# A change to a kernel

A Trainium2 kernel in raw Bass. Each change is traced through the code before it is run; then its result is given, and at the end why.

## The inputs

From the reference program:

~~~python
D_MODEL = 2048
BATCH = 1
SEQ = 256
DEPTH = 2
MEM_TOKENS = 256
EPS = 1e-6
ROPE_THETA = 10000.0
Q_BLOCK = 128
MLA_HEADS = D_MODEL // 256
QK_NOPE_DIM = 128
QK_ROPE_DIM = 64
QK_HEAD_DIM = QK_NOPE_DIM + QK_ROPE_DIM
V_HEAD_DIM = 128
Q_LORA_RANK = D_MODEL // 4
KV_LORA_RANK = D_MODEL // 8
MLA_WIDTH = MLA_HEADS * V_HEAD_DIM
CONV_WIDTH = D_MODEL // 4
CONV_K = 3
MEM_HEADS = 4
MEM_HEAD_DIM = D_MODEL // 16
MEM_WIDTH = MEM_HEADS * MEM_HEAD_DIM
MIX_WIDTH = MLA_WIDTH + CONV_WIDTH + MEM_WIDTH
IN_SPLITS = (Q_LORA_RANK, KV_LORA_RANK, QK_ROPE_DIM, CONV_WIDTH, CONV_WIDTH, CONV_WIDTH, MEM_WIDTH, MIX_WIDTH)
IN_COLS = Q_LORA_RANK + KV_LORA_RANK + QK_ROPE_DIM + 3 * CONV_WIDTH + MEM_WIDTH + MIX_WIDTH
DEPTH_2 = 1
GRID_W = 64
CTX_LEN = 256
N_MIXERS = 3
N_MOD = 6
MLP_HIDDEN = 4 * D_MODEL
NORM_EPS = 1e-6
FNET_GROUPS = 8
FNET_GROUP_DIM = D_MODEL // FNET_GROUPS
HGRN_EXPAND = 128
HGRN_HEADS = D_MODEL // HGRN_EXPAND
HGRN_DK = HGRN_EXPAND
HGRN_CHUNK = 16
def setup_inputs(seed=0):
    out = dict(first_inputs(seed))
    for name, value in second_inputs(seed + 1).items():
        if name != "x":
            out[name + "_2"] = value
    return out
def setup_inputs(seed=0):
    import zlib
    import numpy as np
    out = dict(_drawn_inputs(seed))
    spreads = {}
    factors = {'q_norm_g': 8.0, 'kv_norm_g': 8.0, 'mem_norm_g': 8.0, 'b_mod_2': 6.4, 'norm_g_2': 4.31}
    for name, (base, spread) in spreads.items():
        noise = np.random.default_rng([zlib.crc32(name.encode()), seed]).standard_normal(out[name].shape)
        drawn = base * np.exp(spread * noise) if base else spread * noise
        out[name] = __import__('jax').numpy.asarray(drawn.astype(out[name].dtype))
    for name, factor in factors.items():
        out[name] = (out[name] * factor).astype(out[name].dtype)
    return out
~~~

## The kernel

This version passes the check below. Parts that the changes do not touch are left out, as marked.

~~~python
from contextlib import ExitStack
import concourse.bass as bass
from concourse import mybir
F32 = mybir.dt.float32
F32R = mybir.dt.float32r
I32 = mybir.dt.int32
BF16 = mybir.dt.bfloat16
ALU = mybir.AluOpType
ACT = mybir.ActivationFunctionType
AX_X = mybir.AxisListType.X
P = 128
D = 2048
SEQ = 256
MT = SEQ // P
KT = D // P
DEPTH = 2
HEADS, NOPE, ROPE, VD = 8, 128, 64, 128
QHEAD = NOPE + ROPE
# ... lines 19 to 23 left out
EPS = 1e-6
# ... lines 25 to 45 left out
NG = len(GROUPS)
# ... lines 47 to 49 left out
H_AT = [2 * u for u in UNIT_AT]
# ... lines 51 to 56 left out
FN_H = DEPTH * LH
ML_H = FN_H + 32
END_H = ML_H + 4 * 64
# ... lines 60 to 70 left out
ACT0, DVE0 = act_reads(DEPTH - 1, NG - 1), dve_reads(DEPTH - 1, NG - 1)
DVE1 = DVE0 + 4
BY_TOKEN = (FN_H - 8, ML_H - 8, END_H - 8)
# ... lines 74 to 105 left out
def mod_slots():
# ... lines 107 to 115 left out
    for q in range(2):
        for s in range(64):
            if s % 8 in (2, 3, 5, 6) and (q or s > 8):
                yield ML_H + 64 * q + s
def may_sum(step):
    if step < FN_H:
        s = step % LH
        return 18 <= s < LH - 1 and s not in M3_BUSY and s - 1 not in M3_BUSY and step < BY_TOKEN[0] - 1
    if step < ML_H:
        return step < BY_TOKEN[1] - 1
    return 37 <= (step - ML_H) % 64 <= 44
MOD_LAST = [p[2] for p in MOD_PASS[1:]] + [MOD_UNITS]
GAP_PASS = 2
def pass_of(j):
    return max(c for c, p in enumerate(MOD_PASS) if p[2] <= j)
def mod_plan():
    units, sums, free = {}, {}, -1
    for step in mod_slots():
# ... lines 134 to 136 left out
        if len(units) == MOD_LAST[GAP_PASS]:
            free = ML_H + 8
# ... lines 139 to 143 left out
    return units, sums
MOD_AT, MOD_SUM = mod_plan()
assert len(MOD_AT) == MOD_UNITS and len(MOD_SUM) == len(MOD_PASS) - 1
MOD_END = {c: step for step, c in MOD_SUM.items()}
CV_AT = (4, 5, 9, 10)
# ... lines 149 to 155 stand in the diff
BY_DVE = (slice(768, 1408), slice(1408, D))
PI = 3.1415925
INV_TURN = 0.15915494309189535
ROUNDER = 12582912.0
TURN_PARTS = (6.28125, 0.001934051513671875, 1.255422830581665e-06, 2.430840251310684e-10)
def fourier_tiles(g):
    first = 8 * (g // 4) + g % 4
    return slice(first, first + 5, 4)
# ... lines 164 to 168 left out
def build_program(nc, x, memt, positions, small, w_in, w_uq, w_ukv, w_mk, w_mv, w_o, post_g,
# ... lines 170 to 172 left out
    with ctx:
        origin = nc.sbuf_base + (-nc.sbuf_base) % 64
        def at(name, shape, kb, dt=F32):
            return nc.alloc_sbuf_tensor_at(name, shape, dt, offset=origin + int(kb * 1024))
        def sem(name):
            return ctx.enter_context(nc.semaphore(name))
# ... lines 179 to 184 left out
        X = at("X", [P, MT, D], 112)
        A = 128
# ... lines 187 to 194 left out
        junk = at("junk", [P, D], A, BF16)
# ... lines 196 to 198 left out
        xn = at("xn", [P, MT, D], A + 12)
        csx = at("csx", [P, MT, SEQ], A + 36)
        otok = at("otok", [P, MT, D], A + 12)
# ... lines 202 to 225 left out
        post = at("post", [P, D], A + 44)
# ... lines 227 to 230 left out
        rowb = at("rowb", [P, D], A + 52)
# ... lines 232 to 236 left out
        fin = at("fin", [P, MT, D], A + 36)
        warm = at("warm", [P, SEQ], A + 54, F32R)
        modw = [at(f"modw{i}", [P, 1024], A + 61 + 4 * i) for i in range(MRING)]
        modacc = at("modacc", [P, 1024], A + 73)
        token_dft = at("token_dft", [P, MT, SEQ], A + 32)
# ... lines 242 to 247 stand in the diff
        sel = at("sel", [P, 8], m + 0.53125)
        gs = at("gs", [P, G_CONST], m + 0.5625)
        alike = at("alike", [P, 6 * P], A + 50)
        modT = at("modT", [P, NMOD * KT], m + 0.8125)
        ngs = at("ngs", [P, 4 * KT], m + 1.1875)
# ... lines 253 to 255 left out
        A2 = at("A2", [P, KT], m + 1.6875)
        cv = at("cv", [P, 3 * KT], m + 1.75)
        ropev = at("ropev", [P, 2], m + 1.9375)
        sc = at("sc", [P, 96], m + 1.96875)
        SS, MS, RS = 0, 4, 8
        LS, LM, LR = 12, 16, 20
        NM, RSUM, RINV = 24, 28, 32
# ... lines 263 to 268 stand in the diff
        flat_banks = banks.rearrange("p b n -> p (b n)")
        acc = [flat_banks[:, 1024 * i:1024 * (i + 1)] for i in range(2)]
        M = [banks[:, 4 + i, :] for i in range(4)]
        pair = [flat_banks[:, 1024 * i:1024 * (i + 1)] for i in range(4)]
        MODCOL = 480
        GAP_SUMS = banks[:, 1, 0:32]
        def bank(g):
            return banks[:, g, :]
        raw_in = [sem(f"raw_in{i}") for i in range(RAW)]
        tile_in = [sem(f"tile_in{i}") for i in range(3)]
        keys_copied, keys_scaled, values_scaled = map(sem, ("keys_copied", "keys_scaled", "values_scaled"))
        second_in = [sem(f"second_in{i}") for i in range(2)]
        third_in, second_hi, second_lo, warm_set = map(sem, ("third_in", "second_hi", "second_lo", "warm_set"))
        hi_ready, lo_ready, half_used = sem("hi_ready"), sem("lo_ready"), sem("half_used")
        acc_act, acc_dve = sem("acc_act"), sem("acc_dve")
        ident_in, small_in, post_in = map(sem, ("ident_in", "small_in", "post_in"))
        x_in = [sem(f"x_in{i}") for i in range(MT)]
        mem_in = [sem(f"mem_in{i}") for i in range(4)]
        memr_in = [sem(f"memr_in{i}") for i in range(2)]
        vec_in, rope_in, c_in, dft_in = map(sem, ("vec_in", "rope_in", "c_in", "dft_in"))
        ones_set, pow_set = sem("ones_set"), sem("pow_set")
        rope_step, ang_ready, sin_ready, c_exp, cv_step = map(sem, ("rope_step", "ang_ready", "sin_ready", "c_exp", "cv_step"))
        sq_step, pool_step = sem("sq_step"), sem("pool_step")
        mem_sq, mem_add, mem_sum, mem_ss, mem_rstd, mem_rot, mem_T, mem_row, mem_hi, mem_lo = map(sem, (
            "mem_sq", "mem_add", "mem_sum", "mem_ss", "mem_rstd", "mem_rot", "mem_T", "mem_row", "mem_hi", "mem_lo"))
        x_ss, x_rstd, x_xn, x_T, x_hi, x_lo = map(sem, ("x_ss", "x_rstd", "x_xn", "x_T", "x_hi", "x_lo"))
        LN = ("ss", "rstd", "norm", "T", "hi", "lo")
        lat = [{n: sem(f"{w}_{n}") for n in LN} for w in ("q", "kv")]
        rope_hi, rope_lo = sem("rope_hi"), sem("rope_lo")
        kpe_T, swap_in, rope_prod, rope_out, conv_step = map(sem, ("kpe_T", "swap_in", "rope_prod", "rope_out", "conv_step"))
        S_ready, mx_ready, nm_ready, exp_ready, inv_ready, P_ready, PT_done, PT_out, PV_done, o_out = map(sem, (
            "S_ready", "mx_ready", "nm_ready", "exp_ready", "inv_ready", "P_ready", "PT_done", "PT_out", "PV_done", "o_out"))
        g_tanh, y_val, y_hi, y_lo = map(sem, ("g_tanh", "y_val", "y_hi", "y_lo"))
        row_sq, o_ms, o_rstd, x_new, x_ms = map(sem, ("row_sq", "o_ms", "o_rstd", "x_new", "x_ms"))
        mod_in = [sem(f"mod_in{i}") for i in range(MRING)]
        mod_used, mod_T, mod_out = map(sem, ("mod_used", "mod_T", "mod_out"))
        r_ready, r_T, rows_ready, rows_out = map(sem, ("r_ready", "r_T", "rows_ready", "rows_out"))
        row_in = [sem(f"row_in{i}") for i in range(2)]
        token_done, row_out, x_part = map(sem, ("token_done", "row_out", "x_part"))
        csx_ready, ab_ps, ab_out, ab_val, ab_two, f_ps, f_pq, f_mix, f_hi, f_lo = map(sem, (
            "csx_ready", "ab_ps", "ab_out", "ab_val", "ab_two", "f_ps", "f_pq", "f_mix", "f_hi", "f_lo"))
        x2_xn, x2_T, x2_val, x2_hi, x2_lo = map(sem, ("x2_xn", "x2_T", "x2_val", "x2_hi", "x2_lo"))
        x_copied, x_sum, conv_in, conv_out = map(sem, ("x_copied", "x_sum", "conv_in", "conv_out"))
        sel_set, cv_T, cv_ready, a2_ready = map(sem, ("sel_set", "cv_T", "cv_ready", "a2_ready"))
        x2_T0, x2_T1, x2_hi0, x2_lo0 = map(sem, ("x2_T0", "x2_T1", "x2_hi0", "x2_lo0"))
        first_hi, first_lo = sem("first_hi"), sem("first_lo")
# ... lines 315 to 321 stand in the diff
            if u >= RAW:
                sp.wait_ge(half_used, 2 * (u - RAW) + 2)
            sp.dma_start(dst, src).then_inc(raw_in[u % RAW], 16)
        def loaded(step):
            u = step // 2
            return (third_in, 16) if step == 4 else (raw_in[u % RAW], 16 * (u // RAW + 1))
# ... lines 328 to 335 left out
        def hi_part(step, n):
            for i, s in enumerate(BY_TOKEN):
# ... lines 338 to 340 left out
        def split_hi(act, step):
# ... lines 342 to 344 left out
            if step >= HIR:
                act.wait_ge(half_used, free_after(step))
            nc.scalar.activation(hi_part(step, n), raw[u % RAW][:, (step % 2) * n:(step % 2) * n + n],
                                 ACT.Copy).then_inc(hi_ready, 1)
        def split_lo(dve, step):
            u, n = step // 2, half_of(step)
            dve.wait_ge(hi_ready, step + 1)
            part = slice((step % 2) * n, (step % 2) * n + n)
            nc.vector.tensor_tensor(wlo[u % RAW][:, part], raw[u % RAW][:, part],
                                    hi_part(step, n).bitcast(F32), ALU.subtract).then_inc(lo_ready, 1)
# ... lines 355 to 361 left out
        def fm_half(step, ps, act_in, cols, k0, nk, first, last, width, only=None):
# ... lines 363 to 372 left out
        def tm_half(step, ps, act_in, k0, nk, first, last, width, tokens=range(MT)):
# ... lines 374 to 386 left out
        def pair_of(o, hi, lo, k, narrow_first, first, last):
# ... lines 388 to 400 left out
        def pair_half(step, b0, k0, nk, first, last, only=None):
# ... lines 402 to 427 left out
        def mod(i):
            return modT[:, i * KT:(i + 1) * KT]
        def ng(i):
            return ngs[:, i * KT:(i + 1) * KT]
# ... lines 432 to 559 left out
        def _(act):
            def square(t, n):
                nc.scalar.activation(junk[:, :], X[:, t, :], ACT.Square, scale=D ** -0.5,
                                     accum_out=sc[:, SS + 2 + t:SS + 3 + t]).then_inc(sq_step, 1)
                act.wait_ge(sq_step, n)
            def row_square(tile, n, t):
                q = junk[:, t * 512 + 1024 * (n % 2):(t + 1) * 512 + 1024 * (n % 2)]
                nc.scalar.activation(q, tile, ACT.Square, scale=D ** -0.5,
                                     accum_out=sc[:, PS + PN * t + n:PS + PN * t + n + 1]).then_inc(row_sq, 1)
# ... lines 569 to 571 left out
            def x_squares(stage, t):
                for c in range(2):
                    act.wait_ge(x_new, 2 + 4 * stage + 2 * t + c + 1)
                    nc.scalar.activation(junk[:, 1024 * c:1024 * (c + 1)], X[:, t, 1024 * c:1024 * (c + 1)], ACT.Square, scale=D ** -0.5,
                                         accum_out=sc[:, XP + XN * t + c:XP + XN * t + c + 1]).then_inc(x_part, 1)
                act.wait_ge(x_part, 4 * stage + 2 * t + 2)
# ... lines 578 to 582 left out
            def round_mem(l, f):
# ... lines 584 to 589 left out
                nc.scalar.activation(memh[:, f % 8, :], mem_tile(l, f), ACT.Copy,
                                     scale=gs[:, KT + f:KT + f + 1]).then_inc(mem_hi, 1)
# ... lines 592 to 623 left out
            def ended(act, l, g):
# ... lines 625 to 628 left out
                if name == "mem":
                    for t in range(MT):
                        factor = sc[:, RS + t:RS + t + 1] if l else 1.0
                        w = nc.scalar.activation(mv[:, t, :], a[:, t * 512:(t + 1) * 512], ACT.Copy, scale=factor)
                    w.then_inc(acc_act, 1)
                if name in ("qlat", "kvlat"):
                    w, n = (0, QL) if name == "qlat" else (1, KVL)
                    for t in range(MT):
                        i = nc.scalar.activation(sqlat[:, t, 0:n], a[:, t * 512:t * 512 + n], ACT.Square, scale=n ** -0.5,
                                                 accum_out=sc[:, LS + 2 * w + t:LS + 2 * w + t + 1])
# ... lines 639 to 683 left out
            for l in range(DEPTH):
                base = l * LH
                for s in range(LH):
# ... lines 687 to 723 left out
                    if l == 0 and s == MSCALE_AT:
                        act.wait_ge(mem_rstd, 1)
                        act.wait_ge(acc_act, act_reads(0, 0))
# ... lines 727 to 729 left out
                    if l == 0 and s == MROW_AT + 1:
                        act.wait_ge(mem_T, 1)
                        nc.scalar.activation(mrow[:, :], M[1][:, 0:SEQ], ACT.Copy).then_inc(mem_row, 1)
                    for t in range(MT):
                        if s == X_SQ_AT[l][t]:
                            if l == 0:
                                act.wait_ge(x_in[t], 16)
                            else:
                                act.wait_ge(x_new, 2 * l - 1 + t)
# ... lines 739 to 741 left out
                    for h in range(NH):
                        b = h % 2
                        if s == QK_AT[h]:
                            act.wait_ge(nm_ready, l * NH + h + 1)
                            scale = float(QHEAD if h < HEADS else P) ** -0.5
                            for t in range(MT):
                                w = nc.scalar.activation(prob[:, b, t, :], M[b][:, t * SEQ:(t + 1) * SEQ], ACT.Exp, scale=scale,
                                                         bias=sc[:, NM + 2 * b + t:NM + 2 * b + t + 1],
                                                         accum_out=sc[:, RSUM + 2 * b + t:RSUM + 2 * b + t + 1])
                            w.then_inc(exp_ready, 1)
                        if s == QK_AT[h] + PT_LAG:
                            act.wait_ge(PT_done, l * NH + h + 1)
                            nc.scalar.activation(flat(probT[:, :, :]), M[2], ACT.Copy).then_inc(PT_out, 1)
                        if s == QK_AT[h] + PV_LAG:
                            act.wait_ge(PV_done, l * NH + h + 1)
                            nc.scalar.activation(O[:, h if h < HEADS else h + CT, :], M[3][:, 0:SEQ], ACT.Copy).then_inc(o_out, 1)
# ... lines 758 to 761 left out
                    if X_T_AT[l] <= s < X_T_AT[l] + KT // 2:
                        for f in (2 * (s - X_T_AT[l]), 2 * (s - X_T_AT[l]) + 1):
                            act.wait_ge(x_T, l * KT + f + 1)
                            nc.scalar.activation(Hhi[:, f, :], M[f % 4][:, 0:SEQ], ACT.Copy,
                                                 scale=gs[:, f:f + 1]).then_inc(x_hi, 1)
# ... lines 767 to 780 left out
                    if l == DEPTH - 1 and s == GATE_ROW[2]:
                        act.wait_ge(r_T, 1)
                        nc.scalar.activation(rows[0][:, :], M[0][0:KT, 0:P], ACT.Copy).then_inc(rows_ready, 1)
# ... lines 784 to 786 left out
                    for i in range(8):
                        g = G_OF["gate"] + i
                        if s == H_AT[g + 1] + 1:
                            act.wait_ge(acc_dve, dve_reads(l, g))
                            nc.scalar.activation(xhalf[acc_of(g)][:, :, :], gate[:, i % 2 * 2:i % 2 * 2 + 2, :], ACT.Tanh, scale=0.5).then_inc(g_tanh, 1)
                    for i in range(4):
                        if s == H_AT[G_OF["gate"] + 2 * i + 2] + 2:
                            act.wait_ge(y_val, l * 4 + i + 1)
                            part = GATE_PART[i]
                            nc.scalar.activation(Yhi[:, 4 * part:4 * part + 4, :], gate[:, :, :], ACT.Copy).then_inc(y_hi, 1)
                    for h in range(NH):
                        b = h % 2
                        if s == QK_AT[h] + 1:
                            act.wait_ge(inv_ready, l * NH + h + 1)
                            for t in range(MT):
                                w = nc.scalar.activation(prob[:, b, t, :], prob[:, b, t, :], ACT.Copy,
                                                         scale=sc[:, RINV + 2 * b + t:RINV + 2 * b + t + 1])
                            w.then_inc(P_ready, 1)
            for t in range(MT):
                token_end(0, t)
                row_square(acc[acc_of(NG - 1)][:, t * 512:(t + 1) * 512], 3, t)
                x_squares(0, t)
            for s in range(AHEAD):
                split_hi(act, FN_H + s)
            act.wait_ge(row_sq, 2 * 4 * DEPTH)
            act.sem_inc(acc_act, 1)
            for g in range(KT // 2):
                act.wait_ge(ab_ps, g + 1)
                for f in (2 * g, 2 * g + 1):
                    w = nc.scalar.activation(AB[:, f, :], bank(g)[:, f % 2 * SEQ:(f % 2 + 1) * SEQ], ACT.Copy, scale=A1[:, f:f + 1])
                w.then_inc(ab_out, 1)
            for g in range(KT // 2 + 2):
                if g in (4, 8):
                    split_hi(act, FN_H + AHEAD + g // 8)
                if g >= 2:
                    act.wait_ge(f_mix, g - 1)
                    nc.scalar.activation(Hhi[:, fourier_tiles(g - 2), :], mix[:, g % 2, :, :], ACT.Copy).then_inc(f_hi, 1)
# ... lines 824 to 832 stand in the diff
                    row_squares([acc[n % 2][:, t * 512:(t + 1) * 512] for t in range(MT)], n)
                    act.wait_ge(row_sq, 2 * (4 * DEPTH + n) + 2)
                    act.sem_inc(acc_act, 1)
# ... lines 836 to 843 stand in the diff
            act.sem_inc(acc_act, 1)
            def x2_value(p):
                act.wait_ge(x2_T, p)
                if p >= 2:
                    act.wait_ge(x2_lo, p - 1)
                for f in (2 * p, 2 * p + 1):
                    nc.scalar.activation(vtmp[:, f % 4, :], x2_place(f), ACT.Identity, scale=A2[:, f:f + 1],
                                         bias=modT[:, 3 * KT + f:3 * KT + f + 1]).then_inc(x2_val, 1)
            def x2_round(p):
                act.wait_ge(x2_val, 2 * p + 2)
                nc.scalar.activation(Hhi[:, 2 * p:2 * p + 2, :], vtmp[:, 2 * p % 4:2 * p % 4 + 2, :], ACT.Copy).then_inc(x2_hi, 1)
            act.wait_ge(a2_ready, 1)
            for f, turned, rounded in ((0, x2_T0, x2_hi0), (1, x2_T1, x2_hi)):
                act.wait_ge(turned, 1)
                nc.scalar.activation(vtmp[:, f, :], x2_place(f), ACT.Identity, scale=A2[:, f:f + 1],
                                     bias=modT[:, 3 * KT + f:3 * KT + f + 1]).then_inc(x2_val, 1)
                act.wait_ge(x2_val, f + 1)
                nc.scalar.activation(Hhi[:, f, :], vtmp[:, f, :], ACT.Copy).then_inc(rounded, 1)
            for p in range(1, AHEAD):
                x2_value(p)
                if p == 1:
                    split_hi(act, ML_H + 2)
                x2_round(p)
            def whole_squares(j):
                act.wait_ge(acc_dve, DVE1 + 12 + j + 1)
                row_squares([otok[:, t, j * 512:(j + 1) * 512] for t in range(MT)], j)
            for q in range(4):
                base = ML_H + 64 * q
                for s in range(64):
# ... lines 873 to 879 left out
                    if s in (8, 16, 24, 32):
                        j = s // 8 - 1
                        act.wait_ge(half_used, base + s)
                        nc.scalar.activation(cross[:, :, :], banks[:, 4 * (j % 2):4 * (j % 2) + 4, SEQ:], ACT.Copy).then_inc(m_cross, 1)
                        act.wait_ge(m_sq, 4 * q + j + 1)
                        nc.scalar.activation(Yhi[:, 4 * j:4 * j + 4, :], sqr[:, :, :], ACT.Copy).then_inc(m_hi, 1)
                    if q == 2 and s == 40:
                        act.wait_ge(r_T, 2)
                        nc.scalar.activation(rows[1][:, :], M[3][0:KT, 0:P], ACT.Copy).then_inc(rows_ready, 1)
                        write_row(1)
                    if q == 2 and s == 43:
                        spread_row(1)
                    if q == 3 and s in (41, 49, 61):
                        whole_squares((s - 41) // 8)
            for t in range(MT):
# ... lines 895 to 905 stand in the diff
            def tt(o, a, b, op):
                return nc.vector.tensor_tensor(o, a, b, op)
            def step(ins, n):
                ins.then_inc(rope_step, 1)
                dve.wait_ge(rope_step, n)
            n_rope = 5 + len(TURN_PARTS)
            def angles(part_of):
                if part_of == 0:
# ... lines 914 to 916 left out
                    step(nc.vector.tensor_scalar(cosT[:, :], sinT[:, :], INV_TURN, ROUNDER, ALU.mult, ALU.add), 3)
                    step(nc.vector.tensor_scalar(cosT[:, :], cosT[:, :], ROUNDER, None, ALU.subtract), 4)
                    return
                for i, part in enumerate(TURN_PARTS):
                    step(nc.vector.scalar_tensor_tensor(sinT[:, :], cosT[:, :], -part, sinT[:, :], ALU.mult, ALU.add), 5 + i)
# ... lines 922 to 927 left out
            def residual(n):
                for t in range(MT):
                    nc.vector.scalar_tensor_tensor(X[:, t, :], otok[:, t, :], sc[:, OR + t:OR + t + 1], X[:, t, :],
                                                   ALU.mult, ALU.add).then_inc(x_new, 1)
                dve.wait_ge(x_new, 2 * n + 2)
            def token_residual(stage, t, a, gain):
                dve.wait_ge(row_sq, 2 * (4 * (DEPTH + stage) - 1) + t + 1)
                nc.vector.tensor_reduce(sc[:, OM + t:OM + t + 1], sc[:, PS + PN * t:PS + PN * t + PN], AX_X, ALU.add).then_inc(o_ms, 1)
                tt(otok[:, t, 1536:], a[:, t * 512:(t + 1) * 512], gain[:, 1536:], ALU.mult).then_inc(row_out, 1)
                dve.wait_ge(row_out, 2 * stage + t + 1)
                dve.wait_ge(o_rstd, DEPTH - 1 + 2 * stage + t + 1)
                for c in (slice(0, D // 2), slice(D // 2, D)):
                    nc.vector.scalar_tensor_tensor(X[:, t, c], otok[:, t, c], sc[:, OR + t:OR + t + 1], X[:, t, c],
                                                   ALU.mult, ALU.add).then_inc(x_new, 1)
# ... lines 942 to 951 stand in the diff
                    dve.wait_ge(row_sq, squared + t + 1)
                    w = tt(otok[:, t, n * 512:(n + 1) * 512], a[:, t * 512:(t + 1) * 512], gain[:, n * 512:(n + 1) * 512], ALU.mult)
                return w
            def row_sums():
                return nc.vector.tensor_reduce(sc[:, OM:OM + 2], sc[:, PS:PS + MT * PN].rearrange("p (t n) -> p t n", t=MT), AX_X, ALU.add)
            def mod_unit(at_step):
# ... lines 958 to 969 left out
                else:
                    dve.wait_ge(mod_used, j)
                    nc.vector.scalar_tensor_tensor(modacc[:, :], modw[j % MRING][:, :], co, modacc[:, :],
                                                   ALU.mult, ALU.add).then_inc(mod_used, 1)
            def mod_added(at_step):
                if at_step - 1 in MOD_SUM:
                    c = MOD_SUM[at_step - 1]
                    mods_added(c, M[3][:, MODCOL:MODCOL + 8 * MOD_PASS[c][1]])
            def mods_added(c, sums):
                col, groups, _ = MOD_PASS[c]
                dve.wait_ge(mod_T, c + 1)
                cols = modT[:, col // P:col // P + 8 * groups].rearrange("p (e t) -> p e t", e=groups)
                tt(cols, sums.rearrange("p (t e) -> p e t", e=groups), cols, ALU.add).then_inc(mod_out, 1)
# ... lines 983 to 997 left out
            def wo_ended(l, i):
                dve.wait_ge(post_in, 16 * l + 16)
                scaled_rows(acc[acc_of(G_OF["wo"] + i)], post, i, 2 * (4 * l + i)).then_inc(acc_dve, 1)
            def gate_ended(l, i, part_of):
# ... lines 1002 to 1006 left out
                if part_of == 0:
                    if i >= 2:
                        dve.wait_ge(y_lo, l * 4 + i // 2)
                    tt(two, halves_of(g), xhalf[acc_of(g)][:, :, :], ALU.add).then_inc(acc_dve, 1)
                if part_of == 1:
                    dve.wait_ge(g_tanh, 8 * l + i + 1)
                    nc.vector.scalar_tensor_tensor(two, xhalf[acc_of(g)][:, :, :], 1.0, two, ALU.add, ALU.mult).then_inc(x_sum, 1)
# ... lines 1014 to 1031 left out
            def ended(l, g):
# ... lines 1033 to 1035 left out
                if g in DVE_READS and name != "mem":
                    dve.wait_ge(half_used, l * LH + H_AT[g + 1])
                if name == "uq":
                    dve.wait_ge(swap_in, 5 * l + i + 2)
                    o = qpe[:, i, :]
                    tt(o, a[:, 512:768], cosT[:, :], ALU.mult).then_inc(acc_dve, 1)
                    tt(swap[:, :], swap[:, :], sinT[:, :], ALU.mult).then_inc(rope_prod, 1)
                    dve.wait_ge(rope_prod, 5 * l + i + 2)
                    tt(o, o, swap[:, :], ALU.add).then_inc(rope_out, 1)
# ... lines 1045 to 1089 left out
            for l in range(DEPTH):
                base = l * LH
                for s in range(LH):
# ... lines 1093 to 1129 left out
                    for h in range(NH):
# ... lines 1131 to 1139 left out
                        if s == QK_AT[h] + 1:
                            dve.wait_ge(exp_ready, n)
                            nc.vector.reciprocal(sc[:, RINV + 2 * b:RINV + 2 * b + 2], sc[:, RSUM + 2 * b:RSUM + 2 * b + 2]).then_inc(inv_ready, 1)
# ... lines 1143 to 1148 left out
                    if l == 0 and s in MADD_AT:
# ... lines 1150 to 1153 left out
                        tt(flat(msq[:, 0:4, :]), flat(msq[:, 0:4, :]), flat(msq[:, 4 * i:4 * i + 4, :]), ALU.add).then_inc(mem_add, 1)
                        if i == 3:
                            for n, half in ((3, 2), (4, 1)):
                                dve.wait_ge(mem_add, n)
                                tt(flat(msq[:, 0:half, :]), flat(msq[:, 0:half, :]), flat(msq[:, half:2 * half, :]), ALU.add).then_inc(mem_add, 1)
                    if l == 0 and s == MSUM_AT:
                        dve.wait_ge(mem_sum, 1)
                        nc.vector.tensor_scalar(sc[:, SS:SS + 2], M[0][:, 0:2], 1.0 / D, None, ALU.mult).then_inc(mem_ss, 1)
# ... lines 1162 to 1167 left out
                    if s == MK_END:
                        if l == 0:
                            dve.wait_ge(keys_copied, 1)
                            dve.sem_inc(acc_dve, 1)
                        else:
                            dve.wait_ge(half_used, base + s)
                            tt(mkT[:, :, :], acc[0].rearrange("p (t n) -> p t n", n=SEQ),
                               mrow[:, :].unsqueeze(1).broadcast_to([P, MH, SEQ]), ALU.mult).then_inc(acc_dve, 1)
# ... lines 1176 to 1179 left out
                    for t in range(MT):
                        if s == X_N_AT[l][t]:
                            dve.wait_ge(x_rstd, l + 1)
                            nc.vector.tensor_scalar(xn[:, t, :], X[:, t, :], sc[:, RS + 2 + t:RS + 3 + t], None, ALU.mult).then_inc(x_xn, 1)
# ... lines 1184 to 1207 left out
                    if l == DEPTH - 1 and s == GATE_ROW[0]:
                        dve.wait_ge(mod_out, 2)
                        tt(R[:, 0:KT], mod(2), ng(1), ALU.mult).then_inc(r_ready, 1)
                        nc.vector.scalar_tensor_tensor(A1[:, :], mod(1), 1.0, ng(0), ALU.add, ALU.mult)
                        nc.vector.tensor_scalar(S1[:, :], mod(0), float(SEQ), None, ALU.mult)
# ... lines 1213 to 1216 left out
            dve.wait_ge(acc_dve, DVE0 - 1)
            dve.wait_ge(dft_in, 48)
            for t in range(MT):
                token_residual(0, t, acc[acc_of(NG - 1)], post)
                token_norm(0, t)
                nc.vector.tensor_scalar(csx[:, t, :], token_dft[:, t, :], sc[:, RS + 2 + t:RS + 3 + t], None, ALU.mult).then_inc(csx_ready, 1)
            dve.wait_ge(row_out, 2)
            dve.sem_inc(acc_dve, 1)
            def feature_halves(g):
                dve.wait_ge(ab_val, g + 1)
                of = fourier_tiles(g).start
                tt(UV[:, of, :], AB[:, 2 * g, :], AB[:, 2 * g + 1, :], ALU.add)
                tt(UV[:, of + 4, :], AB[:, 2 * g, :], AB[:, 2 * g + 1, :], ALU.subtract).then_inc(ab_two, 1)
            def mixed(g):
# ... lines 1231 to 1235 left out
                even, odd = both[:, :, 1:P], both[:, :, P + 1:]
                nc.vector.tensor_copy(both_out[:, :, 0:P + 1:P], both[:, :, 0:P + 1:P])
                tt(both_out[:, :, 1:P], even, odd, ALU.subtract)
                tt(both_out[:, :, SEQ - 1:P:-1], even, odd, ALU.add).then_inc(f_mix, 1)
            def mixed_rest(g):
# ... lines 1241 to 1246 stand in the diff
                feature_halves(g)
                if g in (5, 6):
                    mixed(g - 5)
            for g in (2, 3):
                mixed_rest(g - 2)
                mixed(g)
            for g in (2, 4, 6):
                mixed_rest(g)
                mixed_rest(g + 1)
                split_lo(dve, FN_H + 2 + g // 2 - 1)
# ... lines 1257 to 1259 left out
            for s in range(32):
                mod_added(FN_H + s)
                if FN_H + s + AHEAD < ML_H and s >= 2:
                    split_lo(dve, FN_H + s + AHEAD)
                mod_step(FN_H + s)
                if s and s % 8 == 0:
                    i = s // 8 - 1
# ... lines 1267 to 1283 stand in the diff
                tt(Hlo[:, 2 * p:2 * p + 2, :], vtmp[:, 2 * p % 4:2 * p % 4 + 2, :], Hhi[:, 2 * p:2 * p + 2, :].bitcast(F32),
                   ALU.subtract).then_inc(x2_lo, 1)
# ... lines 1286 to 1291 stand in the diff
                    split_lo(dve, ML_H + 2)
            def final_gain(j):
                if j == 0:
                    dve.wait_ge(row_in[1], 16)
                dve.wait_ge(acc_dve, DVE1 + 12 + j + 1)
                for t in range(MT):
                    c = slice(j * 512, (j + 1) * 512)
                    w = tt(fin[:, t, c], otok[:, t, c], rowb[:, c], ALU.mult)
                w.then_inc(fin_step, 1)
            for q in range(4):
                base = ML_H + 64 * q
                for s in range(65 if q < 3 else 64):
                    if s < 64:
                        mod_added(base + s)
                    if s < 64 and base + s + AHEAD < END_H:
                        split_lo(dve, base + s + AHEAD)
# ... lines 1308 to 1311 left out
                    if q == 2 and s == 2:
                        dve.wait_ge(mod_out, 4)
                        tt(R[:, KT:], mod(5), ng(3), ALU.mult).then_inc(r_ready, 1)
                    if q == 3 and s in (42, 50, 61):
                        final_gain((s - 42) // 8 if s < 61 else 2)
                    if s in (8, 16, 24, 32):
# ... lines 1318 to 1320 left out
                        tt(pre[:, :, :], banks[:, 4 * (j % 2):4 * (j % 2) + 4, 0:SEQ], cross[:, :, :], ALU.add).then_inc(m_pre, 1)
# ... lines 1322 to 1327 left out
                    if s in (40, 48, 56, 64):
                        j = s // 8 - 5
                        dve.wait_ge(half_used, base + s)
                        part = otok[:, :, j * 512:(j + 1) * 512]
                        mine = pair[j].rearrange("p (t n) -> p t n", t=MT)
                        if q == 0:
                            nc.vector.tensor_copy(part, mine).then_inc(acc_dve, 1)
                        else:
                            dve.wait_ge(acc_dve, DVE1 + 4 * q)
                            tt(part, mine, part, ALU.add).then_inc(acc_dve, 1)
            dve.wait_ge(acc_dve, DVE1 + 12)
            dve.wait_ge(fin_step, 3)
            last = slice(3 * 512, D)
            for t in range(MT):
                if t == 0:
                    dve.wait_ge(token_done, 3)
                else:
                    dve.wait_ge(half_used, END_H)
                tt(otok[:, t, last], pair[3][:, t * 512:(t + 1) * 512], otok[:, t, last], ALU.add).then_inc(row_out, 1)
                dve.wait_ge(row_out, 4 + t + 1)
                tt(fin[:, t, last], otok[:, t, last], rowb[:, last], ALU.mult).then_inc(fin_step, 1)
                dve.wait_ge(row_sq, 2 * (4 * DEPTH + 4 + 3) + t + 1)
                nc.vector.tensor_reduce(sc[:, OM + t:OM + t + 1], sc[:, PS + PN * t:PS + PN * t + PN], AX_X, ALU.add).then_inc(o_ms, 1)
                dve.wait_ge(fin_step, 3 + t + 1)
                dve.wait_ge(o_rstd, DEPTH - 1 + 4 + t + 1)
                for c in (BY_DVE if t else LAST):
                    nc.vector.scalar_tensor_tensor(X[:, t, c], fin[:, t, c], sc[:, OR + t:OR + t + 1], X[:, t, c],
                                                   ALU.mult, ALU.add).then_inc(x_new, 1)
        @block.tensor
        def _(pe):
# ... lines 1358 to 1394 left out
            def mod_sums(c, sums):
                groups = MOD_PASS[c][1]
                pe.wait_ge(mod_used, MOD_LAST[c])
                pe.wait_ge(sel_set, 1)
                own = sel[:, 0:4] if groups == 4 else sel[:, 4:6]
                for t in range(8):
                    i = mm(sums[:, groups * t:groups * (t + 1)], modacc[:, t * P:(t + 1) * P], own, True, True)
                i.then_inc(mod_T, 1)
            for l in range(DEPTH):
                base = l * LH
                for s in range(LH if l + 1 < DEPTH else LH - 8):
# ... lines 1406 to 1513 left out
                    first, last = s == H_AT[g], s == H_AT[g + 1] - 1
# ... lines 1515 to 1517 left out
                    if name == "mem":
# ... lines 1519 to 1523 left out
                        if step < 2:
                            first_tile(2 * step)
                            first_tile(2 * step + 1).then_inc(half_used, 1)
                            continue
                        if step == 2:
                            second_tile(0)
                            second_tile(1).then_inc(half_used, 1)
# ... lines 1531 to 1537 left out
                        w.then_inc(half_used, 1)
                        continue
                    if first and g == 1:
                        pe.wait_ge(acc_dve, dve_reads(l, 0))
                    if first and g > 1:
                        of = max(g - 2, 0)
                        if of in ACT_READS:
                            pe.wait_ge(acc_act, act_reads(l, of))
                        if of and of in DVE_READS:
                            pe.wait_ge(acc_dve, dve_reads(l, of))
# ... lines 1548 to 1565 left out
                    w.then_inc(half_used, 1)
            def by_token(stage, ps, act_in):
                for t in range(MT):
                    for i in range(8):
                        step = BY_TOKEN[stage] + i
                        if t == 0:
                            if stage == 0:
                                pe.wait_ge(y_lo, (DEPTH - 1) * 4 + GATE_PART.index(i // 2) + 1)
                            pe.wait_ge(lo_ready, step + 1)
                        w = tm_half(step, ps, act_in, 2 * i, 2, i == 0, i == 7, 512, [t])
                        if t:
                            w.then_inc(half_used, 1)
                        elif i == 7:
                            w.then_inc(token_done, 1)
            pe.wait_ge(acc_act, act_reads(DEPTH - 1, NG - 3))
            pe.wait_ge(acc_dve, dve_reads(DEPTH - 1, NG - 3))
            by_token(0, acc[acc_of(NG - 1)], (Yhi, Ylo))
            even, odd = slice(0, P + 1), slice(P + 1, SEQ)
            pe.wait_ge(acc_dve, DVE0 - 1)
            pe.wait_ge(rows_ready, 1)
            sums_read(FN_H)
            for t in range(MT):
                pe.wait_ge(csx_ready, t + 1)
                for g in (0, 1, 4, 5, 6, 7, 2, 3) if t == 0 else range(KT // 2):
                    if t == 0 and g in (2, 3):
                        pe.wait_ge(row_out, g - 1)
                    for j in range(2):
                        f = 2 * g + j
                        o = bank(g)[:, j * SEQ:(j + 1) * SEQ]
                        rows_of = X[:, t, f * P:(f + 1) * P]
# ... lines 1596 to 1598 left out
            for g in range(KT // 2):
                pe.wait_ge(ab_two, g + 1)
                for j in range(2):
                    o = bank(g)[:, j * SEQ:(j + 1) * SEQ]
# ... lines 1603 to 1605 left out
            for s in range(24):
                n = s // 8
                step = FN_H + s
                if step in MOD_SUM:
                    pe.wait_ge(f_pq, KT // 2)
                    mod_sums(MOD_SUM[step], M[3][:, MODCOL:])
                if s % 8 == 0:
                    if n < 2:
                        pe.wait_ge(f_pq, 2 * n + 2)
                    else:
                        pe.wait_ge(acc_act, ACT0 + n - 1)
                        pe.wait_ge(acc_dve, DVE0 + n - 1)
                if s < 8:
                    pe.wait_ge(f_lo, 4 * (s // 4) + 2 * (s % 2) + 2)
                pe.wait_ge(lo_ready, step + 1)
                tm_half(step, acc[n % 2], (Hhi, Hlo), 2 * (s % 8), 2, s % 8 == 0, s % 8 == 7, 512).then_inc(half_used, 1)
            def x2_tile(f, t):
                return nc.tensor.transpose(x2_place(f)[:, t * P:(t + 1) * P], xn[:, t, f * P:(f + 1) * P], ident[:, :])
            pe.wait_ge(acc_act, ACT0 + 2)
# ... lines 1625 to 1635 stand in the diff
            x2_tile(0, 1).then_inc(x2_T0, 1)
            for f in range(2, 8):
                if f == 4:
                    pe.wait_ge(x2_xn, 4)
                w = x2_tile(f, 1)
# ... lines 1641 to 1644 left out
            for q in range(4):
                for s in range(64 if q < 3 else 56):
                    n = s // 8
                    step = ML_H + 64 * q + s
                    if step in MOD_SUM:
                        pe.wait_ge(m_pre, 4 * q + 4)
                        mod_sums(MOD_SUM[step], M[3][:, MODCOL:])
                    if q == 2 and s == 38:
                        pe.wait_ge(m_pre, 4 * q + 4)
                        pe.wait_ge(r_ready, 2)
                        nc.tensor.transpose(M[3][0:KT, 0:P], R[:, KT:], ident[:, :]).then_inc(r_T, 1)
                    if s % 8 == 0:
                        if n < 2:
                            if q:
                                pe.wait_ge(acc_dve, DVE1 + 4 * (q - 1) + 2 * n + 2)
# ... lines 1660 to 1675 left out
                    if n < 4:
                        if step == ML_H:
# ... lines 1678 to 1685 left out
                    w.then_inc(half_used, 1)
                    if q == 0 and s < 4:
                        pe.wait_ge(x2_xn, 2 + len(XN_PART))
# ... lines 1689 to 1691 left out
                                w = x2_tile(f, t)
                        w.then_inc(x2_T, 1)
            pe.wait_ge(m_pre, 16)
            by_token(2, pair[3], (Yhi, Ylo))
            pe.wait_ge(acc_dve, DVE1 + 12 + 1)
# ... lines 1697 to 1703 stand in the diff
    import numpy as np
    import concourse.bacc as bacc
    from concourse.bass_utils import run_bass_kernel_spmd
    a = {k: np.asarray(v) for k, v in inputs.items()}
    def fm(v):
        return np.ascontiguousarray(np.moveaxis(v.reshape(*v.shape[:-1], -1, P), -1, -2))
    pad = np.zeros((DEPTH, P, G_CONST - C_CONV - 3 * CT), np.float32)
    conv = np.moveaxis(a["conv_w"].reshape(DEPTH, 3, CT, P), (1, 2, 3), (3, 2, 1)).reshape(DEPTH, P, 3 * CT)
# ... lines 1712 to 1719 left out
    uq = a["w_uq"].reshape(DEPTH, QL, HEADS // 2, 2, QHEAD)
    uq = np.concatenate([uq[..., :NOPE].reshape(DEPTH, QL, HEADS // 2, 2 * NOPE),
                         uq[..., NOPE:].reshape(DEPTH, QL, HEADS // 2, 2 * ROPE)], axis=3).reshape(DEPTH, QL, HEADS * QHEAD)
# ... lines 1723 to 1734 left out
    out = nc.dram_tensor("out_0", [SEQ, D], F32, kind="ExternalOutput").ap()
# ... lines 1736 to 1738 left out
~~~

## The check

Each version is built for the chip and then run in the instruction-level simulator with its race detector on. The run must end, and the outputs must be finite and agree with the reference within bounds. A version can fail by a data race, a semaphore race, a deadlock, NaN or inf, wrong values, a read of memory that it has not written, or a refusal by the build. The simulator fills memory that was never written with NaN and refuses most reads of bytes that still belong to an earlier tile. The race detector takes semaphore waits and drains, with what follows from them, as order. Queue order serves between TensorE's matmuls and transposes, except in the row-tile case below; on another engine it does not order a compute instruction's write after an earlier compute instruction's read, whatever the distance. It also counts as data races, when nothing orders them, two engines on one PSUM bank and 32-partition quadrant, reads included; two matmuls from different row tiles of one tiling mode into one bank and quadrant; and two Pool instructions in which different Q7 cores both read or both write the same 16 partitions, the cores being counted from each operand's start partition. A wait on an engine's compute instruction covers its earlier compute instructions. Most reads of SBUF or PSUM bytes last written under another tensor's name are refused, padding included.

## Change 1, to the kernel above

~~~diff
--- before.py
+++ after.py
@@ -149,7 +149,7 @@
 ANG_AT = (6, 8, 12, 15)
 GATE_ROW = (114, 116, 118, 121)
 assert MOD_END[1] < LH + GATE_ROW[0] and max(step for step, j in MOD_AT.items() if j < MOD_LAST[GAP_PASS]) < BY_TOKEN[1]
-IDLE = 17
+IDLE = 6
 XN_PART = (slice(0, 512), slice(512, 1024), slice(1024, D))
 LAST = (slice(0, D // 2), slice(D // 2, 3 * D // 4), slice(3 * D // 4, D))
 BY_PE = (slice(0, 512), slice(512, 768))
@@ -242,6 +242,7 @@
         feature_dft = at("feature_dft", [P, 2, SEQ], A + 34)
         early = [at(f"early{i}", [P, 4, 1024], kb, F32R) for i, kb in enumerate((0, 32, 0))]
         m = A + 77
+        dotted = at("dotted", [P, 3 * 512], 48)
         diag = at("diag", [P, P], A + 52)
         ident = at("ident", [P, P], m)
         ones = at("ones", [P, 8], m + 0.5)
@@ -263,6 +264,7 @@
         OM, OR = 46, 48
         POW, EPSC, MX = 50, 52, 54
         PS, PN, XP, XN = 64, 5, 80, 3
+        OO, XO = 88, 92
         cvx = at("cvx", [P, 96], m + 2.34375)
         assert origin + (m + 2.71875) * 1024 <= nc.sbuf_top
         banks = ctx.enter_context(nc.psum_tensor("banks", [P, 8, 512], F32))
@@ -315,7 +317,7 @@
         mem_first = [sem(f"mem_first{i}") for i in range(3)]
         m_cross, m_pre, m_sq, m_hi, m_lo = map(sem, ("m_cross", "m_pre", "m_sq", "m_hi", "m_lo"))
         fin_step, stored = sem("fin_step"), sem("stored")
-        row_diag, row_summed, row_left = sem("row_diag"), sem("row_summed"), sem("row_left")
+        row_done, row_summed, new_ms = sem("row_done"), sem("row_summed"), sem("new_ms")
         def flat(ap):
             return ap.rearrange("p h n -> p (h n)")
         def load_unit(sp, u, dst, src):
@@ -824,9 +826,15 @@
                 if g < KT // 2:
                     act.wait_ge(f_ps, g + 1)
                     nc.scalar.activation(flat(pq[:, g % 2, :, :]), bank(g), ACT.Copy).then_inc(f_pq, 1)
+            def out_square(c, i):
+                nc.scalar.activation(junk[:, c], otok[:, 1, c], ACT.Square, scale=D ** -0.5,
+                                     accum_out=sc[:, OO + i:OO + i + 1]).then_inc(row_done, 1)
             for s in range(32):
                 if FN_H + s + AHEAD < ML_H and s >= 2:
                     split_hi(act, FN_H + s + AHEAD)
+                if s == 27:
+                    act.wait_ge(acc_dve, DVE0 + 3)
+                    out_square(slice(0, 1536), 0)
                 if s and s % 8 == 0:
                     n = s // 8 - 1
                     act.wait_ge(half_used, FN_H + s)
@@ -836,8 +844,11 @@
             for t in range(MT):
                 token_end(1, t)
                 row_square(acc[1][:, t * 512:(t + 1) * 512], 3, t)
-                x_squares(1, t)
-                if t == 0:
+                if t:
+                    act.wait_ge(row_out, 4)
+                    out_square(slice(1536, D), 1)
+                else:
+                    x_squares(1, t)
                     split_hi(act, ML_H)
                     split_hi(act, ML_H + 1)
             act.wait_ge(row_sq, 2 * 4 * (DEPTH + 1))
@@ -895,11 +906,11 @@
                 act.wait_ge(row_out, 4 + t + 1)
                 row_square(otok[:, t, 1536:], 3, t)
             act.wait_ge(o_rstd, DEPTH - 1 + 4 + 2)
-            nc.scalar.activation(diag[:, :], ident[:, :], ACT.Copy, scale=sc[:, OR + 1:OR + 2]).then_inc(row_diag, 1)
+            nc.scalar.activation(diag[:, :], ident[:, :], ACT.Copy, scale=sc[:, OR + 1:OR + 2]).then_inc(row_done, 1)
             for i, c in enumerate(BY_PE):
                 act.wait_ge(row_summed, i + 1)
-                nc.scalar.activation(X[:, 1, c], bank(i)[:, 0:c.stop - c.start], ACT.Copy).then_inc(row_left, 1)
-                act.wait_ge(row_left, i + 1)
+                nc.scalar.activation(X[:, 1, c], bank(i)[:, 0:c.stop - c.start], ACT.Copy).then_inc(row_done, 1)
+                act.wait_ge(row_done, 3 + i + 1)
                 act.dma_start(out[P:2 * P, c], X[:, 1, c]).then_inc(stored, 16)
         @block.vector
         def _(dve):
@@ -942,10 +953,6 @@
             def token_norm(stage, t):
                 dve.wait_ge(x_part, 4 * stage + 2 * t + 2)
                 nc.vector.tensor_reduce(sc[:, MS + 2 + t:MS + 3 + t], sc[:, XP + XN * t:XP + XN * t + XN], AX_X, ALU.add).then_inc(x_ms, 1)
-                if stage == 1 and t == MT - 1:
-                    mods_added(GAP_PASS, GAP_SUMS)
-                    dve.wait_ge(mod_out, GAP_PASS + 1)
-                    nc.vector.scalar_tensor_tensor(A2[:, :], mod(4), 1.0, ng(2), ALU.add, ALU.mult).then_inc(a2_ready, 1)
                 dve.wait_ge(x_rstd, DEPTH + 2 * stage + t + 1)
             def scaled_rows(a, gain, n, squared):
                 for t in range(MT):
@@ -1241,6 +1248,13 @@
                 dve.wait_ge(f_hi, g + 1)
                 two = fourier_tiles(g)
                 tt(Hlo[:, two, :], mix[:, g % 2, :, :], Hhi[:, two, :].bitcast(F32), ALU.subtract).then_inc(f_lo, 1)
+            def out_products(c, i):
+                nc.vector.scalar_tensor_tensor(dotted[:, 0:c.stop - c.start], otok[:, 1, c], 2.0 / D, X[:, 1, c], ALU.mult, ALU.mult,
+                                               accum_out=sc[:, XO + i:XO + i + 1]).then_inc(new_ms, 1)
+            def new_x(c):
+                return nc.vector.scalar_tensor_tensor(X[:, 1, c], otok[:, 1, c], sc[:, OR + 1:OR + 2], X[:, 1, c], ALU.mult, ALU.add)
+            def scaled_x(t, c):
+                nc.vector.tensor_scalar(xn[:, t, c], X[:, t, c], sc[:, RS + 2 + t:RS + 3 + t], None, ALU.mult).then_inc(x2_xn, 1)
             split_lo(dve, FN_H)
             split_lo(dve, FN_H + 1)
             for g in range(KT // 2):
@@ -1267,17 +1281,45 @@
                     if i == 0:
                         dve.wait_ge(row_in[0], 16)
                     scaled_rows(acc[i % 2], rowb, i, 2 * (4 * DEPTH + i)).then_inc(acc_dve, 1)
+                if s == 26:
+                    dve.wait_ge(acc_dve, DVE0 + 3)
+                    out_products(slice(0, 1536), 0)
             dve.wait_ge(acc_dve, DVE0 + 3)
-            for t in range(MT):
-                if t:
-                    split_lo(dve, ML_H)
-                token_residual(1, t, acc[1], rowb)
-                if t:
-                    split_lo(dve, ML_H + 1)
-                token_norm(1, t)
-                for c in XN_PART if t else (slice(0, D // 2), slice(D // 2, D)):
-                    nc.vector.tensor_scalar(xn[:, t, c], X[:, t, c], sc[:, RS + 2 + t:RS + 3 + t], None, ALU.mult).then_inc(x2_xn, 1)
+            token_residual(1, 0, acc[1], rowb)
+            token_norm(1, 0)
+            for c in (slice(0, D // 2), slice(D // 2, D)):
+                scaled_x(0, c)
+            split_lo(dve, ML_H)
+            last = slice(1536, D)
+            dve.wait_ge(row_sq, 2 * (4 * (DEPTH + 1) - 1) + 2)
+            nc.vector.tensor_reduce(sc[:, OM + 1:OM + 2], sc[:, PS + PN:PS + 2 * PN], AX_X, ALU.add).then_inc(o_ms, 1)
+            tt(otok[:, 1, last], acc[1][:, 512:1024], rowb[:, last], ALU.mult).then_inc(row_out, 1)
             dve.wait_ge(row_out, 4)
+            out_products(last, 1)
+            dve.wait_ge(new_ms, 2)
+            dve.wait_ge(row_done, 2)
+            pair_of = sc[:, OO:OO + 8].rearrange("p (w n) -> p w n", w=2)
+            nc.vector.tensor_reduce(pair_of[:, :, 2], pair_of[:, :, 0:2], AX_X, ALU.add).then_inc(new_ms, 1)
+            dve.wait_ge(new_ms, 3)
+            dve.wait_ge(o_rstd, DEPTH - 1 + 4)
+            factor, ms = sc[:, OR + 1:OR + 2], sc[:, MS + 3:MS + 4]
+            nc.vector.scalar_tensor_tensor(sc[:, OO + 3:OO + 4], sc[:, OO + 2:OO + 3], factor, sc[:, XO + 2:XO + 3],
+                                           ALU.mult, ALU.add).then_inc(new_ms, 1)
+            dve.wait_ge(new_ms, 4)
+            nc.vector.scalar_tensor_tensor(ms, sc[:, OO + 3:OO + 4], factor, ms, ALU.mult, ALU.add).then_inc(new_ms, 1)
+            dve.wait_ge(new_ms, 5)
+            nc.vector.tensor_scalar(ms, ms, EPS, None, ALU.max).then_inc(x_ms, 1)
+            new_x(XN_PART[0]).then_inc(x_new, 1)
+            dve.wait_ge(x_rstd, DEPTH + 4)
+            dve.wait_ge(x_new, 9)
+            scaled_x(1, XN_PART[0])
+            mods_added(GAP_PASS, GAP_SUMS)
+            dve.wait_ge(mod_out, GAP_PASS + 1)
+            nc.vector.scalar_tensor_tensor(A2[:, :], mod(4), 1.0, ng(2), ALU.add, ALU.mult).then_inc(a2_ready, 1)
+            new_x(XN_PART[1]).then_inc(new_ms, 1)
+            dve.wait_ge(new_ms, 6)
+            scaled_x(1, XN_PART[1])
+            new_x(slice(1024, 1536)).then_inc(new_ms, 1)
             dve.sem_inc(acc_dve, 1)
             def x2_rest(p):
                 dve.wait_ge(x2_hi, p + 1)
@@ -1286,6 +1328,12 @@
             for f, rounded, left in ((0, x2_hi0, x2_lo0), (1, x2_hi, x2_lo)):
                 dve.wait_ge(rounded, 1)
                 tt(Hlo[:, f, :], vtmp[:, f, :], Hhi[:, f, :].bitcast(F32), ALU.subtract).then_inc(left, 1)
+                if f == 0:
+                    new_x(slice(1536, D)).then_inc(x_new, 1)
+                    dve.wait_ge(x_new, 10)
+                    dve.wait_ge(new_ms, 7)
+                    scaled_x(1, XN_PART[2])
+                    split_lo(dve, ML_H + 1)
             for p in range(1, AHEAD):
                 x2_rest(p)
                 if p == 1:
@@ -1625,11 +1673,11 @@
             pe.wait_ge(acc_dve, DVE0 + 2)
             by_token(1, acc[1], (Hhi, Hlo))
             pe.wait_ge(acc_dve, DVE0 + 3)
+            pe.wait_ge(acc_act, ACT0 + 3)
+            mod_sums(GAP_PASS, GAP_SUMS)
             pe.wait_ge(x2_xn, 1)
             for f in range(8):
                 x2_tile(f, 0)
-            pe.wait_ge(acc_act, ACT0 + 3)
-            mod_sums(GAP_PASS, GAP_SUMS)
             for i in range(IDLE):
                 mm(banks[:, 2 * (i % 2), :], Hhi[:, 0, 0:P], Hhi[:, 0:2, :], True, True)
             pe.wait_ge(x2_xn, 3)
@@ -1697,7 +1745,7 @@
             for i, c in enumerate(BY_PE):
                 mm(bank(i)[:, 0:c.stop - c.start], ident[:, :], X[:, 1, c], True, False)
             pe.wait_ge(fin_step, 3)
-            pe.wait_ge(row_diag, 1)
+            pe.wait_ge(row_done, 3)
             for i, c in enumerate(BY_PE):
                 mm(bank(i)[:, 0:c.stop - c.start], diag[:, :], fin[:, 1, c], False, True).then_inc(row_summed, 1)
 def kernel(**inputs):
~~~

### Trace

1. Hunks in order.
- `IDLE` goes from 17 to 6: filler matmuls into banks 0 and 2.
- `dotted`, [P, 1536] F32, is placed at 48 to 54 KiB.
- `OO, XO = 88, 92` name columns of `sc`.
- `row_diag`, `row_left` become `row_done`, `new_ms`; the semaphore count is unchanged.
- ACT gains `out_square` at s == 27 and after `row_out` 4; `x_squares(1, 1)` goes.
- The tail uses `row_done` values 3, 4, 5.
- `token_norm` loses the mod and A2 block.
- DVE gains `out_products`, `new_x`, `scaled_x`, a product at s == 26, and an unrolled token 1; its last X quarter and `split_lo(dve, ML_H + 1)` sit after `x2_lo0`.
- PE does `mod_sums(GAP_PASS, GAP_SUMS)` before the token-0 transposes and waits `row_done` 3 at the end.

2. Columns of `sc`. The tile is 96 wide. PS covers 64..73 and XP 80..85; the new slice `OO:OO + 8` is 88..95. It ends at m + 2.34375 KiB, where `cvx` begins. As "p (w n)" with w=2, the reduce writes columns 90 and 94 from 88..89 and 92..93. Each is written first: 88, 89 by ACT (`row_done` 2), 92, 93 by DVE (`new_ms` 2). Hidden users of 88..95 cannot be seen.

3. Arithmetic. The new row is X + f·o with o = `otok`. Its mean square is old + f·(2/D)Σox + f²·Σo²/D. Column OO+3 is OO2·f + XO2, and `ms` becomes OO3·f + ms. Is `ms` (MS+3) the old value? `token_norm(0, 1)` wrote it from squares of X after the stage-0 residual; no printed line changes X[:,1] or MS+3 until stage 1. That sum takes all three XP columns, exactly as the stage-1 sum did, so whatever the third column contributes is kept. ACT's square has scale D**-0.5, giving Σo²/D. `junk` is bf16 but the accumulator goes to fp32 `sc`. The form agrees.

4. Can ACT or DVE block in the loop? `acc_dve` is DVE0 at entry, and i = 0, 1, 2 at s = 8, 16, 24 raise it to DVE0+3. DVE waits for that at s=26, ACT at s=27. DVE's s=24 work needs only ACT's s=24 squares and hi splits up to that step. The split sequences (`FN_H+2, +3, +4`, then s=2) give AHEAD = 3. No cycle.

5. `junk` on ACT. `out_square(0)` writes 0:1536; later `row_square(..., 3, 0)` writes 1024:1536 with no direct `row_done` wait. Is it ordered? `split_hi(FN_H+31)` is issued at s=28, after the square. DVE's `split_lo` waits `hi_ready` for it, PE's by_token(1) waits `lo_ready` for step FN_H+31, and ACT reads `acc[1]` only after token 0 finishes. The body of `token_end` is left out, but that read needs that wait. A wait on `hi_ready` covers the earlier square, so the chain orders both writes. Before the square, `row_sq` of n=2 was awaited. For `out_square(1)`, columns 1536:2048 were written by `row_square(..., 3, 1)`: DVE waits `row_sq` 2·11+2 = 24, then its product raises `row_out` to 4, which ACT waits for. Closed.

6. `otok` and `xn` both start at A + 12 with 16 KiB, so token 1's rows coincide. Does an `xn` write destroy `otok` still needed? Part 0:512: `new_x` raises `x_new` to 9, DVE waits 9, then scales. ACT's reads are covered by `row_done` 2, the products by `new_ms` 2. Part 512:1024: `new_ms` 6 is awaited before scaling. Part 1024:2048: two `new_x` calls raise `new_ms` to 7 and `x_new` to 10, both awaited. No part is scaled before its `otok` bytes are consumed, and no `otok` read touches bytes renamed to `xn`.

7. Counts. `x_new`: 2 + 4 + 2 = 8 before token 1, then 9 and 10, the old total. `new_ms`: products 1, 2; reduce 3; factor 4; ms 5; parts 6, 7; every wait matches. `o_rstd` DEPTH-1+4 = 5 equals the old value for t=1; `x_rstd` DEPTH+4 likewise. `o_ms` and `x_ms` still alternate o0, x0, o1, x1. `row_out` still totals 4 before the last stage. `x_part` now stops at 6; the printed waits need at most 6, for token 0. `row_done`: 1, 2, diag 3, copies 4, 5, all by ACT. The `sem_inc(acc_dve, 1)` follows the awaited DVE0+3, giving DVE1.

8. RAW on DVE. `ms` is read after `new_ms` 5; `factor` after `o_rstd`; X[0:512] after `x_new` 9; `otok` last after `row_out` 4. The second product rewrites `dotted[0:512]`, and the `row_out` 4 wait covers the first. The new X writes follow `new_ms` 2, so the products have read the old X. The local name `pair_of` shadows an outer function only inside the DVE body, where no printed line calls it.

9. PSUM. `mod_sums` writes bank 1, columns 0:32. Bank 1 last held `acc[0]` of n=2; PE waits `acc_dve` DVE0+3 and `acc_act` ACT0+3 first. DVE now reads bank 1 after releasing `x2_xn` 3, while PE may run. Does PE write bank 1 then? Fillers use `2 * (i % 2)`, banks 0 and 2, and precede the `x2_xn` 3 wait. The body of `x2_place` is left out; transposes f<8 of token 0 already overlap readers of bank 3 and share time with live GAP_SUMS, which fits banks 4..7. The ML matmuls need `Hhi` tile 0, written by ACT after `a2_ready`, issued by DVE after the `mod_out` wait. So the bank 1 read is over before them. The token 1 read of bank 3 by DVE follows `row_sq` 24, after ACT's read. The Trainium skill's PSUM page warns that two engines on one bank and quadrant collide even when both only read; no printed pair does so.

10. `modacc`. PE waits `mod_used` for MOD_LAST, and the planner's `free = ML_H + 8` keeps the next pass away. A2 and bias both come after `mod_out`, and ACT waits `a2_ready`.

11. Deadlock around the delayed tail. DVE waits `x2_hi0`; ACT needs `a2_ready` (issued) and `x2_T0`; PE needs `x2_xn` 3 (issued). The transposes at f==4 need `x2_xn` 4, also issued before. `x2_xn` 5 comes after `x2_hi0`, while PE needs it only after the first ML step. That step needs `lo_ready` ML_H+1, issued before, and the second tile's `x2_lo`, which comes after the DVE tail. `hi_ready` ML_H+2 was produced by ACT before token 1. `lo_ready` stays in order ML_H, +1, +2. No cycle.

12. `dotted` at 48..54 KiB. The owners of those bytes are left out. `early` ends at 48, X begins at 112. At s=26 PE has finished step FN_H+23 (ACT's `half_used` wait, then `row_sq`), so Fourier operands are dead. `dotted` is never read, so no renamed read arises through it. A live weight buffer there would be fatal, but no printed line puts one there.

13. Weighing. The riskiest access is `scaled_x(1, ...)` over `otok`, closed by `dve.wait_ge(row_done, 2)`, `dve.wait_ge(x_new, 9)`, `dve.wait_ge(new_ms, 6)`, `dve.wait_ge(new_ms, 7)` and `dve.wait_ge(x_new, 10)`; next is the `junk` reuse, closed through `hi_ready`. What remains is the unseen occupant of 48..54 KiB. The printed lines show no fault, so the forecast is that the version passes.

Verdict before the run: it passes the check (chance of passing: 82 in 100).

### Result

The version passed the check. It also gave the right result on a Trainium2 chip.

## Why change 1 passed

A near version failed with a data race:

~~~text
PsumBankConflict: PSUM bank conflict (core 0): Activation READ(banks) and the earlier DVE READ(banks) both use PSUM bank 3, partitions 0-31, and nothing orders them: the earlier instruction is DVE instruction #912 and engine Activation is only synchronized with DVE instructions through #907.
Prior Instruction I-6028 : DVE TensorTensor wait:S[half_used]>=320 out=[dt.float32@otok_79_set+3584:[[4096, 128], [1, 512]]] in=[dt.float32@banks_set+1536:[[4096, 128], [1, 512]], dt.float32@rowb_109_set+1536:[[2048, 128], [1, 512]]] op=AluOpType.mult  update:S[row_out]++1
[cut]
~~~

From that version to this one:

~~~diff
--- before.py
+++ after.py
@@ -150,5 +150,5 @@
 GATE_ROW = (114, 116, 118, 121)
 assert MOD_END[1] < LH + GATE_ROW[0] and max(step for step, j in MOD_AT.items() if j < MOD_LAST[GAP_PASS]) < BY_TOKEN[1]
-IDLE = 4
+IDLE = 6
 XN_PART = (slice(0, 512), slice(512, 1024), slice(1024, D))
 LAST = (slice(0, D // 2), slice(D // 2, 3 * D // 4), slice(3 * D // 4, D))
@@ -1292,13 +1292,9 @@
             split_lo(dve, ML_H)
             last = slice(1536, D)
-            dve.wait_ge(half_used, BY_TOKEN[1] + 8)
-            tt(otok[:, 1, last], acc[1][:, 512:1024], rowb[:, last], ALU.mult).then_inc(row_out, 1)
             dve.wait_ge(row_sq, 2 * (4 * (DEPTH + 1) - 1) + 2)
             nc.vector.tensor_reduce(sc[:, OM + 1:OM + 2], sc[:, PS + PN:PS + 2 * PN], AX_X, ALU.add).then_inc(o_ms, 1)
+            tt(otok[:, 1, last], acc[1][:, 512:1024], rowb[:, last], ALU.mult).then_inc(row_out, 1)
             dve.wait_ge(row_out, 4)
             out_products(last, 1)
-            mods_added(GAP_PASS, GAP_SUMS)
-            dve.wait_ge(mod_out, GAP_PASS + 1)
-            nc.vector.scalar_tensor_tensor(A2[:, :], mod(4), 1.0, ng(2), ALU.add, ALU.mult).then_inc(a2_ready, 1)
             dve.wait_ge(new_ms, 2)
             dve.wait_ge(row_done, 2)
@@ -1318,4 +1314,7 @@
             dve.wait_ge(x_new, 9)
             scaled_x(1, XN_PART[0])
+            mods_added(GAP_PASS, GAP_SUMS)
+            dve.wait_ge(mod_out, GAP_PASS + 1)
+            nc.vector.scalar_tensor_tensor(A2[:, :], mod(4), 1.0, ng(2), ALU.add, ALU.mult).then_inc(a2_ready, 1)
             new_x(XN_PART[1]).then_inc(new_ms, 1)
             dve.wait_ge(new_ms, 6)
~~~

The place that could break most easily is PSUM bank 3 at token 1. `acc[1][:, 512:1024]` is bank 3. After the last matmul of `by_token(1, ...)` two engines want it: ACT in `row_square(acc[1][:, t * 512:(t + 1) * 512], 3, t)` with t = 1, and DVE in `tt(otok[:, 1, last], acc[1][:, 512:1024], ...)`.

Here DVE first executes `dve.wait_ge(row_sq, 2 * (4 * (DEPTH + 1) - 1) + 2)`, which is 24, the count that this ACT square brings. So ACT's read has ended before DVE's starts.

The near version put the product in front of that wait, behind only `half_used` >= `BY_TOKEN[1] + 8`, the 320 in the message. That orders it after PE, not against ACT. The message names the DVE multiply with `row_out` and an ACT read of bank 3; the ACT instruction is the token 1 square, since ACT's next step is `act.wait_ge(row_out, 4)`, which that multiply satisfies, so every later ACT read is ordered after it. The rule comes from the message and the check, reads included. The Trainium skill's PSUM page agrees that ScalarE and VectorE reads of one bank and quadrant collide on hardware.

In the kernel before the change, `token_residual` waits `row_sq` before its `tt`. The near version also placed `mods_added` earlier and had `IDLE = 4`; the message blames neither, and neither was run alone.

The trace in hindsight. The forecast was right. Step 9 decided it: "The token 1 read of bank 3 by DVE follows `row_sq` 24, after ACT's read", which is the order the near version lacked. Step 12 rested on left-out owners of 48 to 54 KiB, step 2 on unseen users of `sc` columns 88 to 95, step 5 partly on the left-out body of `token_end`, step 11 on left-out waits of the first ML steps, and step 9 guessed banks 4 to 7 for `x2_place`. The pass settles these for the simulator, and the chip run gave the right result. The trace named the bank 3 risk in one sentence but ranked the `xn` over `otok` overlap as riskiest.

To carry over. When a fused routine is unrolled and its PSUM read is reordered, check that the read still waits for the other engine's read of the same bank and quadrant, not only for the matmuls that filled it.
